# A change to a kernel

A Trainium2 kernel in Tile. Each change is traced through the code before it is run; then its result is given, and at the end why.

## The inputs

From the reference program:

~~~python
D_MODEL = 1024
BATCH = 1
SEQ = 1024
DEPTH = 1
CHUNK = 64
Q_BLOCK = 128
EPS = 1e-6
DA_HEADS = 8
DA_HEAD_DIM = 64
DA_WIDTH = DA_HEADS * 2 * DA_HEAD_DIM
ROPE_THETA = 10000.0
ML_HEADS = 4
ML_WIDTH = D_MODEL
ML_HEAD_DIM = ML_WIDTH // ML_HEADS
CONV_WIDTH = 4
D_FF = 2816
FFN_RES = 0.5
N_MOD = 9
kernel_name = "hybrid_diffattn_mlstm_macaron_adaln"
~~~

The reference program's inputs, by name, type and shape:

~~~text
x: float32 [1, 1024, 1024]
c: float32 [1, 1024]
w_ada: float32 [1, 1024, 9216]
b_ada: float32 [1, 9216]
g_ff1: float32 [1, 1024]
w1_gate: float32 [1, 1024, 2816]
w1_up: float32 [1, 1024, 2816]
w1_down: float32 [1, 2816, 1024]
g_mix: float32 [1, 1024]
w_in: float32 [1, 1024, 7168]
lambda_q1: float32 [1, 64]
lambda_k1: float32 [1, 64]
lambda_q2: float32 [1, 64]
lambda_k2: float32 [1, 64]
g_subln: float32 [1, 128]
conv_w: float32 [1, 4, 1024]
conv_b: float32 [1, 1024]
w_mq: float32 [1, 4, 256, 256]
w_mk: float32 [1, 4, 256, 256]
w_mv: float32 [1, 4, 256, 256]
w_if: float32 [1, 3, 4, 256, 8]
b_if: float32 [1, 8]
ml_skip: float32 [1, 1024]
g_mlnorm: float32 [1, 1024]
w_proj_a: float32 [1, 1024, 1024]
w_proj_b: float32 [1, 1024, 1024]
w_out: float32 [1, 1024, 1024]
g_ff2: float32 [1, 1024]
w2_gate: float32 [1, 1024, 2816]
w2_up: float32 [1, 1024, 2816]
w2_down: float32 [1, 2816, 1024]
g_final: float32 [1024]
~~~

## The kernel

This version passes the check below. Parts that the changes do not touch are left out, as marked.

~~~python
from contextlib import ExitStack
import numpy as np
import concourse.bass as bass
import concourse.tile as tile
from concourse import mybir
from concourse.masks import make_identity
from concourse._compat import with_exitstack
F32 = mybir.dt.float32
F32R = mybir.dt.float32r
AF = mybir.ActivationFunctionType
ALU = mybir.AluOpType
AX = mybir.AxisListType
# ... lines 13 to 19 left out
KT = 8
# ... lines 21 to 40 left out
class Net:
# ... lines 42 to 125 left out
    def after(self, later, earlier):
        self.tc.add_manual_dep(later.ins, earlier.ins.name,
                               mybir.DependencyInfo(mybir.DependencyClass.NoSync,
                                                    mybir.DependencyReason.DATA), reason="order")
# ... lines 130 to 220 left out
    def ffn(self, wgu, wd, gt, first, plain, hid, after, step, extra=None):
# ... lines 222 to 648 left out
    def dense_pairs(self, psd, rp, ad):
        nc = self.nc
        def bank():
            self.in_step(ad)
            return psd.tile([P, NW], F32, name=self.nm("dn"), tag="dn")
        for q, (kind, x) in enumerate(self.pairs):
# ... lines 655 to 874 left out
    def job_g(self, s, j):
        nc = self.nc
        w = self.unit(self.a["win"][40 + 8 * s + j])
        for n in range(NH):
            ps = self.psdn.tile([P, NW], F32, name=self.nm("gp"), tag="dn")
            ns = slice(n * NW, n * NW + NW)
            for k in range(KT):
                ks = slice(k * P, k * P + P)
                self.mm3(ps, (w[0][:, ks], w[1][:, ks]), (self.uh[k][:, ns], self.ul[k][:, ns]),
                         k == 0, k == KT - 1)
                if k == KT - 1:
                    t = self.t512()
                    if s == 0:
                        nc.scalar.copy(t, ps)
                    else:
                        nc.scalar.activation(t, ps, AF.Exp, scale=-1.0)
                        nc.scalar.activation(t, t, AF.Ln, bias=self.ones[:, 0:1])
                    nc.sync.dma_start(out=self.gd[s][j][:, ns], in_=t)
                if k % 2:
                    yield 6 * 0.216
# ... lines 895 to 921 left out
    def chunk(self):
        while self.jobs:
            c = next(self.jobs[0], None)
            if c is not None:
                self.left -= c
# ... lines 927 to 1282 left out
                      for k in range(KT)]
                for m in range(KT):
                    w = self.unit(self.a["wab"][0, m])
                    if n == 0:
                        nc.sync.dma_start(out=self.h[m], in_=self.hd_[m])
                    p_ = psM.tile([P, NW], F32, name=self.nm("ab"), tag="ab")
                    for k in range(KT):
                        ks = slice(k * P, k * P + P)
                        self.mm3(p_, (w[0][:, ks], w[1][:, ks]), (self.y[k][0][:, ns], self.y[k][1][:, ns]),
                                 k == 0, k == KT - 1)
                    t, tb = self.t512(), self.t512()
                    nc.sync.dma_start(out=t, in_=self.gd[0][m][:, ns])
                    nc.sync.dma_start(out=tb, in_=self.bd[m][:, ns])
                    nc.scalar.activation(t, t, AF.Sigmoid)
                    nc.vector.tensor_mul(t, t, p_)
                    nc.vector.tensor_add(t, t, tb)
                    self.split(t, mh[m][0], mh[m][1])
                for m in range(KT):
                    w = self.unit(self.a["wout"][m])
                    p_ = psO.tile([P, NW], F32, name=self.nm("wo"), tag="wo")
                    for k in range(KT):
                        ks = slice(k * P, k * P + P)
                        self.mm3(p_, (w[0][:, ks], w[1][:, ks]), mh[k], k == 0, k == KT - 1)
                    nc.vector.scalar_tensor_tensor(self.h[m][:, ns], p_, self.mod[5][:, m:m + 1],
                                                   self.h[m][:, ns], op0=ALU.mult, op1=ALU.add)
                    if n == 1 and m == 0:
                        self.new_u()
                    self.norm_behind(2, n, m, lambda: psO.tile([P, NW], F32, name=self.nm("nps"), tag="wo"))
    def dump(self, name, ap, dst=None):
        if name in self.dbg:
            self.nc.sync.dma_start(out=dst if dst is not None else self.a[name], in_=ap)
@with_exitstack
def tile_block(ctx, tc, aps, dbg=()):
    ctx.enter_context(tc.manual_schedule(engines={PE}))
    net = Net(ctx, tc, aps, dbg)
    net.mix_setup()
    net.vp2 = 1.0
    net.qsep = 2.4
    net.gsep = 1.5
    net.vabs = 0.0
    net.ld2 = 6.0
    net.lv = 3.0
    net.ld = 4.0
    net.td = 2
    net.ahead = 400
    net.vlag = 6.0
    net.glag = 8.0
    net.pitch = 3.0
    net.vp_ = 0.8
    net.kw = 5.0
    net.kp = 5.0
    net.hw = 0.0
    net.plain2 = 3
    net.soff = 0.0
    net.voff = 0.32
    net.keep = 90.0
    net.hp_stack = ExitStack()
    net.cp = net.hp_stack.enter_context(tc.tile_pool(name="cp", bufs=1))
    net.hp = net.hp_stack.enter_context(tc.tile_pool(name="hp", bufs=1))
    net.alloc_h()
    net.ada_cond()
    rest = list(range(16, 72))
    def mods(count, pool=None):
        for _ in range(min(count, len(rest))):
            net.ada(rest.pop(0), pool)
    def extra(f, i):
        if i and f >= 0:
            mods(1)
        if f == 0 and i == 0:
            net.store(net.crd, net.crep)
    def step(q, j, bank):
        if q == 0 and j < 4:
            mods(1)
        if 1 <= q <= 2 and j in (1, 5):
            net.fold_gates(2 * q - 2 + j // 5, net.psg, "gu")
        elif 1 <= q <= 2 and j in (3, 7):
            net.fold_turn(2 * q - 2 + j // 7, net.psg, "gu")
        net.norm_step(1, q, j, bank)
        if (q, j) == (6, 9):
            net.lam_setup()
# ... lines 1363 to 1380 stand in the diff
        net.alloc_h()
        net.stage_merge()
        net.sums = None
        net.spans = [slice(0, 512), slice(512, 1024)]
        net.ffn(aps["w2gu"], aps["w2d"], net.mod[8], lambda *a: net.first_norm(2, *a), net.plain2, net.hid2,
                net.out_tail, net.out_step)
def layout(inp):
    f = lambda n: np.asarray(inp[n], dtype=np.float32) if inp[n].dtype == np.float32 else inp[n]
    col = lambda a: a.reshape(-1, P).T
    x = f("x")[0]
    o = {}
    o["xT"] = x.T.reshape(KT, P, T).transpose(1, 0, 2)
    o["crep"] = np.repeat(f("c").reshape(1, D), P, axis=0)
    wa = f("w_ada")[0]
    o["wada"] = wa.T.reshape(72, P, D)
    vec = np.zeros((P, NVEC), np.float32)
    def put(n, a):
        s, w = VEC[n]
        vec[:, s:s + w] = a
    for n in ("b_ada", "g_ff1", "g_mix", "g_ff2", "g_final"):
        put(n, col(f(n).reshape(-1)))
    put("g_subln", f("g_subln").reshape(P, 1))
    put("conv_w", col(f("conv_w").reshape(-1)))
    for n in ("conv_b", "ml_skip", "g_mlnorm"):
        put(n, col(f(n).reshape(-1)))
    bif = f("b_if")[0]
    vec[0:64, VEC["b_i"][0]] = np.repeat(bif[0:4], 16)
    vec[0:64, VEC["b_f"][0]] = np.repeat(bif[4:8], 16)
    o["wif"] = (f("w_if")[0].reshape(3, 4, 2, P, 8).transpose(3, 0, 1, 2, 4).reshape(P, 192))
    sel = np.zeros((P, 32), np.float32)
    sel[np.arange(64), np.arange(64) % 32] = 1.0
    put("sel", sel)
    o["vec"] = vec
    o["lamv"] = np.repeat(np.concatenate(
        [f(n).reshape(1, 64) for n in ("lambda_q1", "lambda_k1", "lambda_q2", "lambda_k2")], axis=1), P, axis=0)
    inv = np.float32(10000.0) ** (-np.arange(0, 64, 2, dtype=np.float32) / np.float32(64))
    ang = inv.astype(np.float32)[:, None] * np.arange(T, dtype=np.float32)[None, :]
    qscale = np.where(np.arange(P) < 64, 0.125, 1.0).astype(np.float32)[:, None]
    o["cos"] = np.tile(np.cos(ang), (4, 1)).astype(np.float32) * qscale
    o["sin"] = np.tile(np.sin(ang), (4, 1)).astype(np.float32) * qscale
    win = f("w_in")[0]
    order = []
    for hd in range(8):
        for half in range(2):
            for base in (0, 1024):
                for c in range(2):
                    s0 = base + hd * 128 + c * 64 + half * 32
                    order.append(np.arange(s0, s0 + 32))
    order.append(np.arange(2048, 7168))
    mtile = lambda w: w.reshape(KT, P, -1, P).transpose(2, 1, 0, 3).reshape(-1, P, D)
    o["win"] = mtile(win[:, np.concatenate(order)])
    o["wv"] = win[:, 2048:3072].reshape(2, 4, P, 4, 256).transpose(3, 0, 2, 1, 4).reshape(4, 2, P, D)
    km = lambda w: w.reshape(4, 2, P, 256).transpose(0, 2, 1, 3).reshape(4, P, 512)
    wq, wk, wv = f("w_mq")[0], f("w_mk")[0], f("w_mv")[0]
    o["wmqkT"] = np.concatenate([km(w.transpose(0, 2, 1)) for w in (wq, wk)], axis=2)
    o["wmv"] = km(wv)
    o["wmvT"] = km(wv.transpose(0, 2, 1))
    o["wab"] = np.stack([mtile(f("w_proj_a")[0]), mtile(f("w_proj_b")[0])])
    o["wout"] = mtile(f("w_out")[0])
    mt = lambda w: w.reshape(KT, P, -1, P).transpose(2, 1, 0, 3).reshape(-1, P, D)
    for i in ("1", "2"):
        o[f"w{i}gu"] = np.stack([mt(f(f"w{i}_gate")[0]), mt(f(f"w{i}_up")[0])], axis=1)
        o[f"w{i}d"] = f(f"w{i}_down")[0].reshape(FT, P, D)
    return {k: np.ascontiguousarray(a) for k, a in o.items()}
def kernel(**inputs):
    import concourse.bacc as _bacc
    from concourse.bass_utils import run_bass_kernel_spmd as _run
    nc = _bacc.Bacc("TRN2", target_bir_lowering=False, num_devices=1, dynamic_dma_scratch_size=512)
    arrays = layout(inputs)
    aps = {n: nc.dram_tensor(n, a.shape, F32, kind="ExternalInput").ap() for n, a in arrays.items()}
    aps["out"] = nc.dram_tensor("out", (P, KT, T), F32, kind="ExternalOutput").ap()
    with tile.TileContext(nc) as tc:
        tile_block(tc, aps)
    r = _run(nc, [arrays], core_ids=[0])
    got = r.results[0]["out"]
    return np.ascontiguousarray(got.transpose(1, 0, 2).reshape(D, T).T)[None]
~~~

## The check

Each version is built for the chip and then run in the instruction-level simulator with its race detector on. The run must end, and the outputs must be finite and agree with the reference within bounds. A version can fail by a data race, a semaphore race, a deadlock, NaN or inf, wrong values, a read of memory that it has not written, or a refusal by the build. The simulator fills memory that was never written with NaN and refuses most reads of bytes that still belong to an earlier tile. Tile gives a tile its slot at its first write; tiles of one tag take their slots in the order in which the code first writes them, while other ready work may be reordered; a deadlock over slots is found when the kernel is built.

## Change 1, to the kernel above

~~~diff
--- before.py
+++ after.py
@@ -1363,18 +1363,18 @@
     def after(n, i, m, bank):
         net.sum_square(n, i, m)
     net.ffn(aps["w1gu"], aps["w1d"], net.mod[2], net.first_start, 3, net.hid1, after, step, extra)
-    net.in_step = lambda pool: mods(2, pool)
+    net.in_step = lambda pool: mods(4, pool)
     with ExitStack() as net.outer:
         with ExitStack() as gst:
-            net.pairs = [("o", x) for x in range(1, 4)] + [("g", x) for x in range(4)]
+            net.pairs = [("o", x) for x in range(1, 4)] + [("g", x) for x in range(0)]
             net.stage_in(gst)
             net.set_lnexp(net.last_sig)
-            order = "qvvvvqqqgqqgqqgggggg"
+            order = "qvvvvqqqggqggqggqggqgggggggg"
             src = {"q": [net.job_qk(hd) for hd in range(8)], "v": [net.job_v(hp) for hp in range(4)],
-                   "g": [net.job_g(s, j) for s in (1, 0) for j in range(KT) if s or j >= 2 * 4]}
+                   "g": [net.job_g(s, j) for s in (1, 0) for j in range(KT) if s or j >= 2 * 0]}
             net.jobs = [src[c].pop(0) for c in order] + [net.job_b(n, m) for n in range(NH) for m in range(KT)]
             net.y = None
-            net.left = 4 * 21.1 + 8 * 20.7 + (16 - 2 * 4) * 10.4 + 16 * 5.2
+            net.left = 4 * 21.1 + 8 * 20.7 + (16 - 2 * 0) * 10.4 + 16 * 5.2
             net.stage_mlstm(net.pitch)
         net.stage_attn(net.left - net.keep)
     with tc.tile_pool(name="hp2", bufs=1) as net.hp:
~~~

### Trace

1. Hunk by hunk.
 - `mods(2, pool)` becomes `mods(4, pool)`: up to four `ada` calls per dense bank, through the pool passed as `ad`.
 - `net.pairs` loses `("g", 0..3)`, so three `o` pairs remain and tag `dn` of `psd` gets fewer tiles.
 - `order` grows from 20 to 28 letters.
 - `src["g"]` changes its bound from `j >= 8` to `j >= 0`, which adds `job_g(0, j)` on tag `dn` of `psdn`, `t512`, `unit` and `gd[0]`.
 - `net.left` gains 8 × 10.4.

2. Does `order` match the lists? The letters split as `qvvvvqqq`, four times `ggq`, then eight `g`. That gives q = 1+3+4 = 8, v = 4 and g = 8+8 = 16. The sources hold 8, 4 and 2 × 8 = 16. No `pop(0)` meets an empty list and no job stays unqueued, so this place closes.

3. Who now writes `gd[0]`? Before, `if s or j >= 2 * 4` was false for every s = 0, j in 0..7, so only the four `g` pairs could have supplied its eight entries. Now `job_g(0, 0)` through `job_g(0, 7)` each run n = 0, 1 and issue `nc.sync.dma_start(out=self.gd[s][j][:, ns], in_=t)`. That is 16 writes covering all eight entries and both halves. The merge reads `self.gd[0][m][:, ns]` for m in 0..7, so coverage is complete.

4. Is the stored form right? The s = 0 branch does `nc.scalar.copy(t, ps)`, the raw product, and the merge then applies `AF.Sigmoid`. The s = 1 branch stores ln(1 + exp(-x)) and is unchanged. Raw with a later sigmoid is consistent.

5. Weights for s = 0: `win[40 + j]` spans 40..47. The layout has 2048 + 5120 = 7168 columns, which is 56 tiles, so the highest index of all, 40 + 8 + 7 = 55, is in bounds.

6. Does each new job accumulate correctly? For n = 0, k = 0 starts the group, k = 7 ends it, and the copy out follows in program order under `if k == KT - 1`. Yields at k = 1, 3, 5 leave a bank open between chunks. `chunk` always advances `self.jobs[0]`, so a second job does not open a group inside the first. A ScalarE copy from PSUM to SBUF is legal, and the DMA reads SBUF. It closes the same way for the middle trip (j = 3) and the last (j = 7, n = 1).

7. Are all modulation tiles still computed? `rest` has 56 entries. `step` takes 4 at q = 0. `extra` takes one for each f ≥ 0 with nonzero i; FT = 2816/128 = 22, so if i runs over two halves that is 22, leaving 30. The body of `dense_pairs` is left out. A pair of 128-row tiles over two halves of 512 needs four banks, and `bank()` calls `in_step` once for each. Then 3 × 4 × 4 = 48 covers 30, as 7 × 4 × 2 = 56 did. The `min(count, len(rest))` bound stops over-popping. With only two calls per pair it would be 24, six short, but four `[P, 512]` outputs do not fit in two such tiles.

8. Could four `ada` calls per bank starve a slot? They come in sequence before `psd.tile`, and each is the same call as before. The body of `ada` and the buffer count of `ad` are left out; nothing printed holds a tile across calls.

9. Does the longer queue outlive its operands? Costs through the last q: 8 × 20.7 + 4 × 21.1 + 8 × 10.4 = 333.2, against 270.8 before with two g's ahead. So later q jobs run later relative to the chunks. `stage_mlstm`, `stage_attn` and the pool of `uh`/`ul` are left out, so whether `gst` owns them, or whether attention drains a q job on demand, cannot be read.

10. `net.left` check: a job yields 2 × 4 × 6 × 0.216 = 10.37, matching 10.4. The new total is 84.4 + 165.6 + 166.4 + 83.2 = 499.6, against 416.4. The budget `net.left - net.keep` handed to attention therefore counts the added jobs.

11. Order of `job_b`: it still follows every g, so `gd[1]` is written first as before. The s = 0 gates come after all s = 1 gates and are read only in the merge.

12. Weighing. No certain fault appears in the printed lines. The riskiest new access is the merge's read of `gd[0]`, closed by the store in `job_g` for all j. The residual risks are late q jobs and the operands' lifetime across the closing of `gst`. The forecast is a pass.

Verdict before the run: it passes the check (chance of passing: 71 in 100).

### Result

The version passed the check. It also gave the right result on a Trainium2 chip.

## Why change 1 passed

A near version read memory that it had not written, or went out of bounds:

~~~text
RuntimeError: Attempt to read data for sbuf tensor mod8_96 (id: 20) accessed memory that's uninitialized
~~~

From that version to this one:

~~~diff
--- before.py
+++ after.py
@@ -1364,5 +1364,5 @@
         net.sum_square(n, i, m)
     net.ffn(aps["w1gu"], aps["w1d"], net.mod[2], net.first_start, 3, net.hid1, after, step, extra)
-    net.in_step = lambda pool: mods(2, pool)
+    net.in_step = lambda pool: mods(4, pool)
     with ExitStack() as net.outer:
         with ExitStack() as gst:
~~~

The likeliest place to break was the supply of modulation tiles. `dense_pairs` runs `self.in_step(ad)` once per bank, and that hook also feeds `mods`. Dropping the four `("g", x)` pairs therefore drops calls to `ada`, which have nothing to do with gate products.

`rest = list(range(16, 72))` holds 56 entries. `step` takes 4 and, on the trace's reading of the left-out loops, `extra` takes 22, which leaves 30. At four banks per pair (also left out), three pairs with `mods(2, pool)` remove 24, and with `mods(4, pool)` up to 48, so the list empties. The kernel before the change had seven pairs: 7 × 4 × 2 = 56.

The near version differs only in `net.in_step = lambda pool: mods(2, pool)`, and its run stopped at an uninitialized read of `mod8_96`. A shortfall of six would leave entries 66 to 71. At eight per vector, since 72 tiles serve `N_MOD = 9`, those belong to the last vector, `net.mod[8]`, which is passed to the second `net.ffn`. The message names that tensor but not the reading instruction.

The rule comes from the code and the message: every entry of `rest` must be popped before its column of the vector is read.

The moved gates hold because `job_g(0, j)` stores all of `gd[0]` raw and the merge applies `AF.Sigmoid`.

The trace in hindsight. The forecast was right. Step 7 decided it: 30 entries remain, and 3 × 4 × 4 = 48 covers them. The same count with two per bank gives 24, and the near run's message about `mod8_96` fits that shortage of six. 

Step 7 rested on left-out lines for the range of `i` in `extra` and for four banks per pair. Step 8 left the buffering behind four `ada` calls open, and step 9 left the late q jobs and the lifetime of `uh` and `ul` open. The simulator pass settles these for the check, and the correct result on a Trainium2 chip shows that run was sound too.

To carry over. When work is removed from a loop whose per-bank hook also drains another work list, recount the hook's calls times its batch against what remains on that list before its results are read.
